# A change to a kernel

A Trainium2 kernel in raw Bass. Each change is traced through the code before it is run; then its result is given, and at the end why.

## The inputs

From the reference program:

~~~python
D_MODEL = 1024
BATCH = 1
SEQ = 256
DEPTH = 1
DEC_BATCH = 8
DEC_SEQ = 8
PAST_LEN = 2048
PAGE_SIZE = 128
HG_W = D_MODEL // 2
HG_DK = 128
HG_DV = 128
HG_H = HG_W // HG_DK
HG_CHUNK = 64
RW_W = D_MODEL - HG_W
RW_N = 64
RW_H = RW_W // RW_N
RW_DECAY_LORA = 64
RW_A_LORA = 64
RW_G_LORA = 128
HG_COLS = 2 * HG_H * HG_DK + 2 * HG_H * HG_DV
RW_COLS = 3 * RW_W + RW_DECAY_LORA + RW_A_LORA + RW_G_LORA
MIX_W = HG_H * HG_DV + RW_W
N_EXPERTS = 32
TOP_K = 4
D_FF = D_MODEL
SWIGLU_LIMIT = 7.0
SWIGLU_ALPHA = 1.702
MOE_BLOCK = 128
NORM_EPS = 1e-6
RW_GN_EPS = 64e-5
kernel_name = "hymba_style_hgrn2_rwkv7_moe_step"
F32 = jnp.float32
_drawn_inputs = setup_inputs
def setup_inputs(seed: int = 0) -> dict:
    key = jax.random.key(seed)
    keys = jax.random.split(key, 32)
    ks = iter([keys[j] for j in range(32)])
    def nrm(shape, s):
        return jax.random.normal(next(ks), shape, F32) * s
    L = DEPTH
    return {
        "x_prompt": nrm((BATCH, SEQ, D_MODEL), 1.0),
        "x_sample": nrm((DEC_BATCH, DEC_SEQ, D_MODEL), 1.0),
        "state_hgrn": nrm((L, DEC_BATCH, HG_H, HG_DK, HG_DV), 0.5),
        "state_rwkv": nrm((L, DEC_BATCH, RW_H, RW_N, RW_N), 0.2),
        "state_shift": nrm((L, DEC_BATCH, D_MODEL), 1.0),
        "norm_mix": 1.0 + nrm((L, D_MODEL), 0.05),
        "w_in": nrm((L, D_MODEL, HG_COLS + RW_COLS), D_MODEL ** -0.5),
        "lb_logits": nrm((L + 1, HG_H * HG_DK), 1.0),
        "hg_norm_w": 1.0 + nrm((L, HG_DV), 0.05),
        "rw_mu": jax.random.uniform(next(ks), (L, RW_COLS), F32, 0.0, 1.0),
        "rw_w0": nrm((L, RW_W), 0.5),
        "rw_w2": nrm((L, RW_DECAY_LORA, RW_W), 0.1),
        "rw_a0": nrm((L, RW_W), 0.1),
        "rw_a2": nrm((L, RW_A_LORA, RW_W), 0.1),
        "rw_g2": nrm((L, RW_G_LORA, RW_W), RW_G_LORA ** -0.5),
        "rw_k_k": 0.85 + nrm((L, RW_W), 0.05),
        "rw_k_a": 1.0 + nrm((L, RW_W), 0.05),
        "rw_r_k": nrm((L, RW_H, RW_N), 0.1),
        "rw_lnx_w": 1.0 + nrm((L, RW_W), 0.05),
        "rw_lnx_b": nrm((L, RW_W), 0.01),
        "w_out": nrm((L, MIX_W, D_MODEL), MIX_W ** -0.5),
        "norm_ffn": 1.0 + nrm((L, D_MODEL), 0.05),
        "w_router": nrm((L, D_MODEL, N_EXPERTS), D_MODEL ** -0.5),
        "b_router": nrm((L, N_EXPERTS), 0.01),
        "w_gate_up": nrm((L, N_EXPERTS, D_MODEL, 2 * D_FF), D_MODEL ** -0.5),
        "b_gate_up": nrm((L, N_EXPERTS, 2 * D_FF), 0.01),
        "w_down": nrm((L, N_EXPERTS, D_FF, D_MODEL), D_FF ** -0.5),
        "b_down": nrm((L, N_EXPERTS, D_MODEL), 0.01),
        "norm_final": 1.0 + nrm((D_MODEL,), 0.05),
    }
def setup_inputs(seed=0):
    import zlib
    import numpy as np
    out = dict(_drawn_inputs(seed))
    spreads = {}
    factors = {'rw_k_k': 3.363, 'b_gate_up': 8.0, 'b_down': 8.0}
    for name, (base, spread) in spreads.items():
        noise = np.random.default_rng([zlib.crc32(name.encode()), seed]).standard_normal(out[name].shape)
        drawn = base * np.exp(spread * noise) if base else spread * noise
        out[name] = __import__('jax').numpy.asarray(drawn.astype(out[name].dtype))
    for name, factor in factors.items():
        out[name] = (out[name] * factor).astype(out[name].dtype)
    return out
~~~

## The kernel

This version passes the check below. Parts that the changes do not touch are left out, as marked.

~~~python
import math
from contextlib import ExitStack
import concourse.bass as bass
from concourse import mybir
P = 128
F32 = mybir.dt.float32
F32R = mybir.dt.float32r
I32 = mybir.dt.int32
U32 = mybir.dt.uint32
ALU = mybir.AluOpType
ACT = mybir.ActivationFunctionType
AX = mybir.AxisListType
DM = 1024
KT = DM // P
NP_, NS, TS = 256, 8, 8
NT = NP_ + NS * TS
NTP = NT + NS
TOFF, TN = [0, 128, 256], [128, 128, 64]
HGH, RWH, RN = 4, 8, 64
# ... lines 20 to 22 left out
NE, TOPK, DFF = 32, 4, 1024
CAP = 64
# ... lines 25 to 29 left out
NPAIR, NQUAD = NE // 2, NE // 4
NGU, NDN, NWS = 4, 2, 8
TORD = (2, 0, 1)
# ... lines 33 to 54 left out
PROJ = proj_tiles()
VTILES = range(8, 12)
def psum_units():
    u, turn, ends = [], [0], []
    def add(stage, n=1, at=None, ended=True):
        k = sum(1 for s, _, _ in u if s == stage)
        for i in range(n):
            if at is None:
                u.append((stage, k + i, turn[0] % 8))
                turn[0] += 1
            else:
                u.append((stage, k + i, at[i]))
            if ended:
                ends.append((stage, k + i))
    def end(stage, k):
        ends.append((stage, k))
# ... lines 71 to 93 left out
        for stage, o in (("wpre", 0), ("apre", 4)):
# ... lines 95 to 147 left out
    add("proj", ended=False)
# ... lines 149 to 155 stand in the diff
    turn[0] += 4
# ... lines 157 to 174 left out
    end("S0", 0)
    end("S0", 1)
# ... lines 177 to 188 stand in the diff
    add("yc", 1, (6,))
# ... lines 190 to 219 left out
    return out + [("down", NE - 1, j) for j in range(NDN)]
# ... lines 221 to 227 stand in the diff
    slot, before, had, n = [], [], {}, 0
# ... lines 229 to 254 left out
    before, had = [], {}
# ... lines 256 to 260 left out
def build(nc, A, O):
    ctx = ExitStack()
    with ctx:
        def sb(name, shape, dt=F32):
            return ctx.enter_context(nc.sbuf_tensor(name, shape, dt))
        sems = {}
        def S(name):
            if name not in sems:
                sems[name] = ctx.enter_context(nc.semaphore(name))
            return sems[name]
        def later(name, n, dt):
            return ctx.enter_context(nc.sbuf_tensor(name, [P, n], dt, side="right"))
        with nc.sbuf_tensor("hTb", [P, KT * NTP], F32, side="right") as hTb, \
                nc.sbuf_tensor("lor", [P, 6 * P], F32, side="right") as lorb:
# ... lines 275 to 281 left out
        def at(o, n):
            return ring[:, o:o + n]
# ... lines 284 to 290 left out
        rr, rk, rv, rg, rs, ra, rkk, rbon = (marr(i) for i in range(5, 13))
# ... lines 292 to 295 left out
        hT = hTb[:, :].rearrange("p (c t) -> p c t", t=NTP)
# ... lines 297 to 300 left out
        TCOL = [0, 320, 224]
        TROW = [TCOL[0] + NE, TCOL[1], TCOL[2] + NE]
        ones = sb("ones", [P, P])
# ... lines 304 to 324 left out
        st = sb("st", [P, 16])
# ... lines 326 to 333 left out
        banks = [ctx.enter_context(nc.psum_tensor(f"bank{i}", [P, 512], F32)) for i in range(8)]
        def U(stage, k):
            return DONE[stage, k - 1]
        def bank(stage, i):
            return banks[BANK[UPOS[stage, i]]]
        ITOK, CBASE = 12288, 16384
# ... lines 340 to 348 left out
        ks, qp = xx
# ... lines 350 to 360 left out
        K_, Rb_, Rk_ = quart(at(K0, W5)), quart(at(CBASE + W5, W5)), quart(at(CBASE + 2 * W5, W5))
        lvl_tmp = at(K0, 1280)
        qm = at(K0, 2304)
        qmd = qm.rearrange("p (j q x) -> p j q x", j=HGH, q=NS)[:, :, :, 0:TS]
        hosx = at(K0 + 2304, 256).rearrange("p (y v) -> p y v", v=P)
        vtok = at(K0 + W5, 1024).rearrange("p (a d) -> p a d", d=512)
        vtoks = at(K0 + W5 + 1024, 256).rearrange("p (j v) -> p j v", v=RN)
        btok = hTb[:, 0:1024].rearrange("p (a d) -> p a d", d=512)
        ktok = hTb[:, 1024:2048].rearrange("p (a d) -> p a d", d=512)
        bks = lor[:, :, :].rearrange("p a t -> p (a t)")[:, 0:512].rearrange("p (s j v) -> p s j v", s=2, v=RN)
# ... lines 371 to 381 stand in the diff
        s0t = [t.rearrange("p (b j c v) -> p b j c v", b=2, j=4, c=2) for t in (mix[:, 3 * W5:3 * W5 + 1024], at(A0, 1024))]
        um = [at(ITOK + 512 * j, 512).rearrange("p (b v) -> p b v", b=NS) for j in range(4)]
# ... lines 384 to 402 left out
        accT = [mix[:, 0:1024], mix[:, 1024:2048], mix[:, 2048:2560]]
# ... lines 404 to 418 left out
        xg = [mix[:, X0 + 2048:X0 + 4096], mix[:, X0:X0 + 2048]]
        gain, gain2, gain_row = xg[0][:, 0:DM], xg[0][:, DM:DM + 512], xg[0][0:1, DM:2 * DM]
        rawf, lorf = raw[:, :, :].rearrange("p a t -> p (a t)"), lor[:, :, :].rearrange("p a t -> p (a t)")
        sel = [mix[:, X0 + 4096:X0 + 4352], mix[:, X0 + 4352:X0 + 4608], rawf[:, 384:640]]
        selg = rawf[:, 0:384].rearrange("p (a n s) -> p a n s", n=2, s=CAP)
# ... lines 424 to 442 left out
        yrow = [ring[:, 0:DM], ring[:, DM:2 * DM], ring[:, 2 * DM:2 * DM + 512]]
# ... lines 444 to 457 left out
        def _(sync):
# ... lines 459 to 504 left out
            sync.wait_ge(S("unit_filled"), U("proj", 28))
# ... lines 506 to 512 stand in the diff
            load(h[:, 1, :], xp[0, P:2 * P, :], "x_in")
# ... lines 514 to 579 left out
            outs = O[1].rearrange("b t d -> (b t) d")
# ... lines 581 to 590 stand in the diff
            def link(ins):
                n[0] += 1
                ins.then_inc(S("pool_chain"), 1)
                pool.wait_ge(S("pool_chain"), n[0])
# ... lines 595 to 598 left out
            g.memset(ones[:, :], 1.0).then_inc(S("ident_ready"), 1)
# ... lines 600 to 648 left out
# ... lines 649 to 655 stand in the diff
            pool.wait_ge(S("hs2_ready"), 1)
            pool.dma_start(O[2][0, 0].rearrange("h k v -> k h v"), hs[:, :, :]).then_inc(S("hgrn_out"), 16)
# ... lines 658 to 669 stand in the diff
            pool.wait_ge(S("pst_ready"), 1)
            pool.dma_start(O[3][0, 0].rearrange("h v k -> v h k"), pout[:, :].rearrange("p (h k) -> p h k", k=RN))\
                .then_inc(S("prompt_state_out"), 16)
            ors = O[6][0].rearrange("(b c) h v k -> c v b h k", c=2)
            for q in range(4):
                pool.wait_ge(S("sout_ready"), q + 1)
# ... lines 676 to 681 stand in the diff
            pool.wait_ge(S("hgrn_out"), 16 * (NS + 1))
        @block.tensor
        def _(pe):
            mm = nc.tensor.matmul
            def free(stage, i):
# ... lines 687 to 693 stand in the diff
                ins.then_inc(S("unit_filled"), 1)
            pe.wait_ge(S("ident_ready"), 1)
            def turn_rows(tile_, c_):
                tn_ = 72 if tile_ == 2 else P
                last_ = nc.tensor.transpose(bank("hT", c_)[:, P * tile_:P * tile_ + tn_], h[0:tn_, tile_, P * c_:P * c_ + P],
                                            ident[0:tn_, 0:tn_])
# ... lines 700 to 702 left out
            filled(nc.tensor.transpose(bank("nmT", 0)[:, 0:KT], prow[0:KT, :], ident[0:KT, 0:KT]), "nmT")
# ... lines 704 to 709 left out
            def proj_part(n_, c0, c1):
                j, chunk, k = PROJ[n_]
                if c0 == 0:
                    pe.wait_ge(S(f"ring{chunk % NSLOT}"), 16 * (chunk // NSLOT + 1))
                    free("proj", n_)
                b_, nn = bank("proj", n_), NTP if j >= 16 else NT
                if j in VTILES:
                    w_ = slot(chunk)
                    for o_ in range(2):
                        for c in range(KT):
                            if k == 0:
                                last_ = mm(b_[:, 256 * o_:256 * o_ + 256], hT[:, c, P * o_:P * o_ + P], w_[:, c, :], start=(c == 0), stop=(c == KT - 1))
                            elif o_ == 0:
                                for p_ in range(2):
                                    last_ = mm(b_[64 * p_:64 * p_ + 64, 0:P], hT[:, c, NP_:NT], w_[:, c, P * p_:P * p_ + P], start=(c == 0), stop=(c == KT - 1))
                    filled(last_, "proj")
                    return
                for c in range(c0, c1):
                    if n_ == 0:
                        pe.wait_ge(S(("hT_ready", "hTo_lb_ready")[c % 2]), c // 2 + 1)
                        if c == 4:
                            pe.wait_ge(S("w00_bdr_in"), 16)
                    if n_ == 1:
                        pe.wait_ge(S("hT_ready"), KT // 2 + c + 1)
                    last_ = mm(b_[:, 0:nn], slot(chunk)[:, c, P * k:P * k + P], hT[:, c, 0:nn], start=(c == 0), stop=(c == KT - 1))
                    if n_ == 0 and c < KT - 1:
                        last_.then_inc(S("raw_ho_part"), 1)
                if c1 == KT:
                    filled(last_, "proj")
# ... lines 739 to 778 left out
            filled(nc.tensor.transpose(bank("params", 0)[:, 0:NPAR], prow[0:NPAR, :], ident[0:NPAR, 0:NPAR]), "params")
# ... lines 780 to 856 left out
            for half, b in enumerate((b0, b1)):
                t0 = P + 64 * half
                for j in range(4):
                    last = mm(b[:, 256 + 64 * j:320 + 64 * j], hs[:, j, :], qp[:, j, t0:t0 + 64], start=False, stop=True,
                              skip_group_check=True)
# ... lines 862 to 868 stand in the diff
                    for part in range(2):
# ... lines 870 to 903 left out
            def half(x):
                return slice(64 * x, 64 * x + 64)
# ... lines 906 to 942 left out
            def far(a_, p_):
                return 1 - a_ if p_ else a_
# ... lines 945 to 958 stand in the diff
# ... lines 959 to 1007 left out
            proj_part(27, 4, KT)
# ... lines 1009 to 1039 stand in the diff
            proj_part(29, 0, 4)
# ... lines 1041 to 1043 left out
            for j in range(4):
                for p in range(2):
# ... lines 1046 to 1055 stand in the diff
            b = [free("R0", 0), free("R0", 1)]
# ... lines 1057 to 1065 left out
            for s, src in enumerate((ra, rk)):
                for j in range(4):
                    for p in range(2):
                        o = 256 * s + 64 * j
                        last = mm(b[half(p), o:o + 64], src[half(p), j, NP_:NT], ident[half(p), half(p)], start=True, stop=True)
# ... lines 1071 to 1080 stand in the diff
                for j_ in range(4):
# ... lines 1082 to 1115 left out
            for x in range(8):
                for a in (1, 0):
                    for p in range(2):
                        last = mm(b[a][half(p), half(x)], UW[half(a), p, x // 4, x % 4, 64:128], btok[half(a), x // 4, head(x, p)],
# ... lines 1120 to 1136 stand in the diff
                        x_ = 4 * tile_ + j_
                        last_ = mm(bY_[tile_][half(p_), half(4 * a_ + j_)], sS[c][half(p_), j_, :], Qt[a_][half(p_), x_, :],
                                   start=False, stop=True, skip_group_check=True)
                last_.then_inc(S("y_chained"), 1)
            def out_part(x, c0, c1):
                tile_, half_ = XO[x]
                tn_, to_ = TN[tile_], TOFF[tile_]
                if c0 == 0:
                    free("xo", x)
                    pe.wait_ge(S("mix_hg"), 1)
                    pe.wait_ge(S("x0_wo0_in"), 32)
                if c1 > 4:
                    pe.wait_ge(S("x1_wo1_in"), 32)
                    pe.wait_ge(S("mix_rw"), TORD.index(tile_) + 1)
                for c_ in range(c0, c1):
                    lhs_ = hq[:, c_, to_:to_ + tn_] if c_ < 4 else yy[tile_][:, c_ - 4, :]
                    for h_ in ((0, 1) if tile_ == 2 else (half_,)):
                        o_ = bank("xo", x)[64 * h_:64 * h_ + 64, :] if tile_ == 2 else bank("xo", x)[:, :]
                        last_ = mm(o_, lhs_, wo[c_ // 4][:, c_ % 4, 512 * h_:512 * h_ + 512],
                                   start=(c_ == 0), stop=(c_ == KT - 1))
                if c1 == KT:
                    filled(last_, "xo")
            def centered(n_):
                tile_ = TORD[n_]
                if tile_ < 2:
                    pe.wait_ge(S("Y_ready"), tile_ + 1)
                else:
                    pe.wait_ge(S("Ys_ready"), 1)
                b_ = free("yc", n_)
                filled(mm(b_[:, 0:4 * TN[tile_]], center[:, :], tiled(yyf, tile_), start=True, stop=True), "yc")
# ... lines 1167 to 1259 left out
            def own_values(swap):
                for j_ in range(4):
                    for k_ in range(2):
                        for a_ in range(2):
                            tile_, r_ = a_ ^ swap, half(a_)
                            for p_ in range(2):
                                o_ = bY_[tile_][half(p_), half(4 * a_ + j_)]
# ... lines 1267 to 1272 left out
                            if (j_, k_) == (3, 1):
                                if swap == 0:
                                    last_.then_inc(S("y_part"), 1)
# ... lines 1276 to 1290 stand in the diff
            centered(2)
# ... lines 1292 to 1370 left out
            def down(e, j):
                w = arrived("down", e, j)
                if PLACE["down", e, j] == FIRST:
# ... lines 1374 to 1389 stand in the diff
                tile_, half = OUT[u]
# ... lines 1391 to 1395 left out
            def whole_rows(o, u, l_, y_, r, start, stop):
                tile_, half = OUT[u]
                tn_ = TN[tile_]
                for g in ((0, 1) if tile_ == 2 else (half,)):
                    o_ = o[64 * g:64 * g + 64, :] if tile_ == 2 else o[:, :]
# ... lines 1401 to 1404 left out
            def scatter(p, u):
                if p + u == 0:
                    pe.wait_ge(S("gateT_ready"), 1)
                if u == 0:
                    pe.wait_ge(S("scat_ready"), p + 1)
                    pe.wait_ge(S("y_read"), 2 * p + 2)
                elif u > 1:
                    pe.wait_ge(S("acc_added"), 5 * p + u - 1)
                o = bY[u % 2]
                last_ = split_rows(o, u, both, p > 0)
                if p == 0:
                    tile_, half = OUT[u]
                    tn_, to_ = TN[tile_], TOFF[tile_]
                    for g in ((0, 1) if tile_ == 2 else (half,)):
                        o_ = o[64 * g:64 * g + 64, :] if tile_ == 2 else o[:, :]
                        last_ = mm(o_, gateT[:, to_:to_ + tn_], bdr[:, 512 * g:512 * g + 512], start=False, stop=True,
                                   skip_group_check=True)
                last_.then_inc(S("scattered"), 1)
# ... lines 1423 to 1457 left out
            def sample_states(q):
                if q < 2:
                    pe.wait_ge(S("xg_ready"), 3 + q)
# ... lines 1461 to 1466 left out
            def gates_turned():
                pe.wait_ge(S("sout_ready"), 4)
                pe.wait_ge(S("gates_done"), 3)
                for tile_ in range(3):
# ... lines 1471 to 1488 stand in the diff
                    up(e, c)
# ... lines 1490 to 1494 left out
                        gates_turned()
# ... lines 1496 to 1503 stand in the diff
                        spread_gain(GAIN.index((e, c)))
# ... lines 1505 to 1564 left out
            last_e, last_p = NE - 1, NPAIR - 1
            pe.wait_ge(S("gu_read"), 2 * last_e)
            up_chunks(last_e, 0, KT)
            pe.wait_ge(S("h1_ready"), last_e)
# ... lines 1569 to 1575 stand in the diff
            def last_down(j_, half_):
                if half_:
                    pe.wait_ge(S(("mid_in", "end_in")[j_]), 32)
                w_ = wslot[SLOT[PLACE["down", last_e, j_]]] if half_ else arrived("down", last_e, j_)
                last_ = down_part(last_e % 2, j_, w_, last_e % 2, bGT, 2 * half_, 2 * half_ + 2)
                if half_:
                    last_.then_inc(S("w_used"), 1)
            last_down(0, 0)
            last_down(0, 1)
            pe.wait_ge(S("scat_ready"), NPAIR)
            pe.wait_ge(S("y_read"), last_e)
            pe.wait_ge(S("xg_ready"), NE + 3)
            pe.wait_ge(S("gates_out"), NPAIR)
            split_rows(ends[0], 0, even, False, (0,)).then_inc(S("scattered"), 1)
# ... lines 1590 to 1601 stand in the diff
# ... lines 1602 to 1607 left out
        def _(act):
            a = nc.scalar.activation
            cp = nc.scalar.copy
            def wait_filled(stage, i):
                act.wait_ge(S("unit_filled"), U(stage, i + 1))
                return bank(stage, i)
            def ready(ins, stage):
                ins.then_inc(S(f"{stage}_ready"), 1)
# ... lines 1616 to 1633 left out
            for c in range(1, KT, 2):
                b = wait_filled("hT", c)
                cp(hT[:, c, NT:NTP], b[:, NT:NTP])
                a(hT[:, c, 0:NT], b[:, 0:NT], ACT.Copy, scale=pcol("nm", c)).then_inc(S("hTo_lb_ready"), 1)
            act.wait_ge(S("params_ready"), 5)
            a(der[:, 0:4], der[:, 0:4], ACT.Sigmoid).then_inc(S("hTo_lb_ready"), 1)
            def state_tokens(stage, dst, dsts):
                for tile_ in range(2):
                    ready(cp(dst[:, tile_, :], wait_filled(stage, tile_)[:, :]), stage)
                ready(cp(dsts[:, :, :], wait_filled(stage, 2)[:, 0:256].rearrange("p (j v) -> p j v", v=P)), stage)
            def masked(jj):
                if jj:
                    act.wait_ge(S("unit_filled"), U("hsend", 4))
# ... lines 1647 to 1657 stand in the diff
                if 12 <= j < 16 or j < 4:
                    if nraw >= 2:
                        act.wait_ge(S("raw_used"), nraw - 1)
                    dst = hq if j < 4 else hg
# ... lines 1662 to 1729 left out
                if n == 23:
# ... lines 1731 to 1737 left out
                    for q in range(4):
                        b = wait_filled("s0t", q)
                        if q == 2:
                            act.wait_ge(S("unit_filled"), U("hos", 2))
                        ready(cp(s0t[q // 2][:, q % 2].rearrange("p j c v -> p (j c v)"), b[:, :]), "s0t")
                if 24 <= n < 28:
                    for q in (2 * n - 48, 2 * n - 47):
                        for jx in range(HGH):
                            o, t0 = hs0[:, q, jx, :], NP_ + TS * q + TS - 1
                            ins = a(o, o, ACT.Copy, scale=hf[:, jx, t0:t0 + 1])
                    ins.then_inc(S("hs0_decayed"), 1)
                if n == 27:
# ... lines 1750 to 1759 stand in the diff
# ... lines 1760 to 1762 left out
            for p in range(2):
                b, o = wait_filled("R0", p)[:, :].rearrange("p (x v) -> p x v", v=RN), RA[:, p, :, :, 0:64].rearrange("p a j x -> p (a j) x")
# ... lines 1765 to 1792 left out
                src_ = bank("Y0", tile)[:, :].rearrange("p (a j t) -> p j a t", a=2, j=4)
                ready(cp(yy[tile].rearrange("p j (a t) -> p j a t", a=2), src_), "Y")
# ... lines 1795 to 1808 left out
                a(rs1[0:tn, tile, 1:2], rs1[0:tn, tile, 0:1], ACT.Sqrt, scale=1.0 / DM, bias=epst[0:tn, 0:1]).then_inc(S("rms"), 1)
# ... lines 1810 to 1862 left out
            def gain_out(x, o):
                act.wait_ge(S("gathered"), NE + x + 1)
                ready(cp(o, banks[5][:, :]), "xg")
# ... lines 1866 to 1879 left out
            def gates_out(p):
# ... lines 1881 to 1887 stand in the diff
                t0, t1, t2 = (b[:, TROW[x]:TROW[x] + TN[x]] for x in range(3))
# ... lines 1889 to 1897 left out
            def expert(e):
# ... lines 1899 to 1931 left out
# ... lines 1932 to 1941 stand in the diff
# ... lines 1942 to 1950 left out
            a(yhi[0:64, 1, :], banks[3][0:64, :], ACT.Copy, scale=gc[0:64, 1:2]).then_inc(S("y_read"), 1)
            def squares(tile, n, col):
                act.wait_ge(S("yres_done"), n)
                a(junk2[:, 0:accT[tile].shape[1]], accT[tile], ACT.Square, accum_out=st[:, col:col + 1]).then_inc(S("ssq"), 1)
            def root(dst, src):
                a(dst, src, ACT.Sqrt, scale=1.0 / DM, bias=epst[:, 0:1]).then_inc(S("rms"), 1)
# ... lines 1957 to 1962 left out
            root(st[:, 6:7], st[:, 6:7])
# ... lines 1964 to 1969 stand in the diff
            n = [0]
            def link(ins):
                n[0] += 1
                ins.then_inc(S("dve_chain"), 1)
                dve.wait_ge(S("dve_chain"), n[0])
            def signal(ins, name):
                ins.then_inc(S(name), 1)
            def wait_filled(stage, i):
                dve.wait_ge(S("unit_filled"), U(stage, i + 1))
                return bank(stage, i)
# ... lines 1980 to 1983 left out
            v.tensor_copy(par[:, 0:KT], wait_filled("nmT", 0)[:, 0:KT]).then_inc(S("params_ready"), 1)
# ... lines 1985 to 1997 left out
            v.tensor_copy(rrow[:, 0:NT], wait_filled("bc", 0)[:, 0:NT]).then_inc(S("params_ready"), 1)
            v.tensor_copy(par[:, KT:NPAR], wait_filled("params", 0)[:, KT:NPAR]).then_inc(S("params_ready"), 1)
# ... lines 2000 to 2163 left out
            def spread(k, x):
                return rep(mC[:, k, :], 8 if x < 2 else 4)
            def held(stage, k, x):
                return wait_filled(stage, k)[:, 0:512 if x < 2 else 256].rearrange("p (x t) -> p x t", t=64)
# ... lines 2168 to 2178 stand in the diff
                for x in range(PARTS[i]):
                    src = held("Z", upto(i - 1) + x, x)
                    signal(v.tensor_tensor(Z_[x], src, spread(i + 1, x), ALU.mult), "Z_ready")
            def take_w(i):
# ... lines 2183 to 2189 stand in the diff
            def take_t(i):
# ... lines 2191 to 2197 stand in the diff
                        v.tensor_tensor(T_[x][0:64], T_[x][0:64], src[64:128], ALU.add)
# ... lines 2199 to 2279 left out
                src = bank("S0", a)[:, 256 * tile:256 * tile + 256].rearrange("p (j v) -> p j v", v=RN)
# ... lines 2281 to 2362 left out
            def select_gates(p):
                if p:
                    dve.wait_ge(S("selg_turned"), p)
                for tile_ in range(3):
                    tn_ = TN[tile_]
                    for x in range(2):
                        k = 2 * p + x
                        last_ = v.tensor_scalar(selg[0:tn_, tile_, x, :], iota[0:tn_, 0:CAP], rnk[0:tn_, tile_, k:k + 1], None, ALU.is_equal)
                signal(last_, "selg_ready")
# ... lines 2372 to 2456 left out
            def gate_columns(p):
                dve.wait_ge(S("scat_ready"), p + 1)
# ... lines 2459 to 2465 stand in the diff
                        ins = v.tensor_reduce(gc[64 * y:64 * y + 64, x:x + 1], b[r, k:k + 449:224], AX.X, ALU.add)
# ... lines 2467 to 2486 left out
            def expert(e):
# ... lines 2488 to 2524 left out
                if e % 2 and e > 1:
                    p = (e - 3) // 2
# ... lines 2527 to 2536 stand in the diff
            select_gates(0)
# ... lines 2538 to 2543 left out
            v.tensor_scalar(yhi[64:128, 0, :], banks[3][64:128, :], gc[64:128, 1:2], None, ALU.mult).then_inc(S("y_read"), 1)
            for u in range(5):
# ... lines 2546 to 2557 stand in the diff
_OUTS = [(1, NP_, DM), (NS, TS, DM), (1, 1, HGH, P, P), (1, 1, RWH, RN, RN), (1, 1, DM),
# ... lines 2559 to 2565 left out
    arrays, ins = {}, {}
# ... lines 2567 to 2569 left out
        ins[name] = nc.dram_tensor(f"in_{name}", a.shape, _mybir.dt.from_np(a.dtype), kind="ExternalInput").ap()
# ... lines 2571 to 2574 left out
~~~

## The check

Each version is built for the chip and then run in the instruction-level simulator with its race detector on. The run must end, and the outputs must be finite and agree with the reference within bounds. A version can fail by a data race, a semaphore race, a deadlock, NaN or inf, wrong values, a read of memory that it has not written, or a refusal by the build. The simulator fills memory that was never written with NaN and refuses most reads of bytes that still belong to an earlier tile.

## Change 1, to the kernel above

~~~diff
--- before.py
+++ after.py
@@ -149,7 +149,6 @@
     add("T", 2)
     add("Us")
     add("gRk", 3)
-    add("Yt", 2, (3, 7))
     end("proj", 29)
     add("Z", 2, (5, 6))
     add("atok", 2, (4, 3))
@@ -177,12 +176,10 @@
     add("Q", 2, (0, 1))
     add("sendl", 1, (2,))
     add("sendh", 1, (5,))
-    add("Y0", 2, (6, 7), ended=False)
+    add("Y0", 2, (6, 7))
     add("yc", 1, (2,))
-    end("Y0", 0)
-    end("Y0", 1)
+    u.append(("xo", 1, 0))
     add("var", 1, (5,))
-    u.append(("xo", 1, 0))
     add("yc", 1, (1,))
     u.append(("xo", 2, 3))
     add("var", 1, (4,))
@@ -221,7 +218,7 @@
 PIECES = weight_pieces()
 PLACE = {x: k for k, x in enumerate(PIECES)}
 EW = 8
-WIDE = range(PLACE["up", EW + 2, 0], PLACE["up", NE - 1, 0])
+WIDE = range(PLACE["up", EW + 2, 0], PLACE["up", NE - 2, 0])
 ONCE = (8, 17, 26, 35, 44, 53)
 FIRST = 9
 def piece_slots():
@@ -371,11 +368,14 @@
         us = at(K0 + 2 * W5, 256).rearrange("p (j t) -> p j t", t=64)
         rRs = at(K0 + 2 * W5 + 256, 256).rearrange("p (j v) -> p j v", v=RN)
         assert K0 + 2 * W5 + 512 <= RING
-        yts = rRs
+        yts = lorb[:, 512:768].rearrange("p (j v) -> p j v", v=RN)
         def query(j, q):
             return at(6144 + 512 * j + 64 * q, 64)
         def own_query(j):
             return at(6144 + 512 * j, 576).rearrange("p (q x) -> p q x", q=NS)[:, :, 0:TS]
+        def own_read(j, part):
+            o = 6144 + 512 * j + (256 if part else 32)
+            return at(o, 288).rearrange("p (q x) -> p q x", q=4)[:, :, 0:TS]
         RA = at(4096, 2048).rearrange("p (g a j x) -> p g a j x", g=2, a=2, x=P)
         UW = at(6144, 2048).rearrange("p (g a j x) -> p g a j x", g=2, a=2, x=P)
         s0raw = at(6144, 2048).rearrange("p (b h k) -> p b h k", b=4, h=RWH)
@@ -506,7 +506,7 @@
             load(wo[0], w_out[:, 0:4, :], "x0_wo0_in")
             bg = A["b_gate_up"][0].rearrange("e (c f) -> (e c) f", c=2)
             sync.wait_ge(S("hgrn_out"), 16 * (NS + 1))
-            sync.wait_ge(S("unit_filled"), U("S0", 2))
+            sync.wait_ge(S("unit_filled"), U("Y0", 2))
             load(wo[1], w_out[:, 4:8, :], "x1_wo1_in")
             load(h[0:64, 2, :], xs.rearrange("b t d -> (b t) d"), "x_in")
             load(h[:, 0, :], xp[0, 0:P, :], "x_in")
@@ -581,10 +581,12 @@
             sync.wait_ge(S("y_done"), 1)
             for g in range(2):
                 sync.dma_start(outs[:, 512 * g:512 * g + 512], yrow[2][64 * g:64 * g + 64, :]).then_inc(S("y_out"), 16)
-            for tile in range(2):
-                sync.wait_ge(S("y_done"), tile + 2)
-                sync.dma_start(O[0][0, P * tile:P * tile + P, :], yrow[tile]).then_inc(S("y_out"), 16)
-            sync.wait_ge(S("y_out"), 64)
+            sync.wait_ge(S("y_done"), 2)
+            sync.wait_ge(S("y_right"), 1)
+            sync.dma_start(O[0][0, 0:P, :], yrow[0]).then_inc(S("y_out"), 16)
+            sync.wait_ge(S("y_done"), 3)
+            sync.dma_start(O[0][0, P:2 * P, 0:512], yrow[1][:, 0:512]).then_inc(S("y_out"), 16)
+            sync.wait_ge(S("y_out"), 80)
         @block.gpsimd
         def _(pool):
             n = [0]
@@ -649,7 +651,7 @@
             g.tensor_copy(iota[:, :], iotai[:, :]).then_inc(S("consts_ready"), 1)
             link(g.memset(qm, 0.0))
             pool.wait_ge(S("qp_ready"), 1)
-            g.tensor_copy(qmd, qp[:, :, NP_:NT].rearrange("p j (q t) -> p j q t", t=TS)).then_inc(S("qm_ready"), 1)
+            g.tensor_copy(qmd, qp[:, :, NP_:NT].rearrange("p j (q t) -> p j q t", t=TS)).then_inc(S("qm_gain_ready"), 1)
             pool.wait_ge(S("rw_ready"), 1)
             g.tensor_copy(hx[:, 0:2 * W5].rearrange("p (x t) -> p x t", t=64), mC[:, 6:7, :].broadcast_to([P, 2 * W5 // 64, 64]))\
                 .then_inc(S("eye_ready"), 1)
@@ -658,12 +660,11 @@
             pool.wait_ge(S("unit_filled"), U("s0t", 4))
             link(g.memset(at(6144, 2048), 0.0))
             for j in range(4):
-                ins = g.tensor_copy(own_query(j), rkk[:, j, NP_:NT].rearrange("p (q t) -> p q t", t=TS))
-            ins.then_inc(S("qm_ready"), 1)
-            pool.wait_ge(S("unit_filled"), U("Rs", 2))
-            for j in range(4):
-                ins = g.tensor_copy(own_query(j), rr[:, j, NP_:NT].rearrange("p (q t) -> p q t", t=TS))
-            ins.then_inc(S("qm_ready"), 1)
+                g.tensor_copy(own_query(j), rkk[:, j, NP_:NT].rearrange("p (q t) -> p q t", t=TS))
+                for part in range(2):
+                    t0 = NP_ + 32 * part
+                    ins = g.tensor_copy(own_read(j, part), rr[:, j, t0:t0 + 32].rearrange("p (q t) -> p q t", t=TS))
+            ins.then_inc(S("qm_gain_ready"), 1)
             pool.wait_ge(S("hsend_ready"), 8)
             for b in range(NS):
                 pool.dma_start(O[5][0, b].rearrange("h k v -> k h v"), hs0[:, b]).then_inc(S("hgrn_out"), 16)
@@ -676,6 +677,10 @@
                 for c in range(2):
                     pool.dma_start(ors[c][:, q], sout[q][64 * c:64 * c + 64].rearrange("p j (h k) -> p (j h) k", h=2))\
                         .then_inc(S("rwkv_out"), 16)
+            pool.wait_ge(S("xg_ready"), NE + 2)
+            for tile in range(2):
+                pool.wait_ge(S("yres_done"), 2 * tile + 3)
+                g.tensor_tensor(yrow[tile][:, 512:DM], accT[tile][:, 512:DM], gain[:, 512:DM], ALU.mult).then_inc(S("qm_gain_ready"), 1)
             pool.wait_ge(S("shift_out"), 16 * (NS + 1))
             pool.wait_ge(S("prompt_state_out"), 16)
             pool.wait_ge(S("rwkv_out"), 128)
@@ -687,7 +692,8 @@
                 n_ = UPOS[stage, i]
                 if BEFORE[n_] is not None:
                     s, k, _ = UNITS[BEFORE[n_]]
-                    s, k = {"nmT": ("params", 1), "bc": ("params", 2), "params": ("params", 3), "hT": (("hT", "hTo_lb")[k % 2], k // 2), "S0": ("S", k + 2), "Y0": ("Y", k), "xo": ("xo", k + 1)}.get(s, (s, k))
+                    s, k = {"nmT": ("params", 1), "bc": ("params", 2), "params": ("params", 3), "gN": ("gram", k), "gT": ("gram", k + 3),
+                         "gK": ("gram", k + 6), "gRb": ("gram", k + 9), "gRk": ("gram", k + 12), "hT": (("hT", "hTo_lb")[k % 2], k // 2), "S0": ("S", k + 2), "Y0": ("Y", k), "xo": ("xo", k + 1)}.get(s, (s, k))
                     pe.wait_ge(S(f"{s}_ready"), k + 1)
                 return banks[BANK[n_]]
             def filled(ins, stage):
@@ -862,7 +868,7 @@
                 filled(last, "ho")
             proj_part(22, 4, 6)
             pe.wait_ge(S("hs0_in"), 16)
-            pe.wait_ge(S("qm_ready"), 1)
+            pe.wait_ge(S("qm_gain_ready"), 1)
             b = free("hosa", 0)
             for y in range(2):
                 for q4 in range(NS // 2):
@@ -945,14 +951,14 @@
             def make_z(i):
                 if i == 0:
                     pe.wait_ge(S("gM_ready"), 3)
-                    pe.wait_ge(S("gN_ready"), 3)
+                    pe.wait_ge(S("gram_ready"), 3)
                 else:
                     pe.wait_ge(S("W_ready"), upto(i - 1))
                 product("Z", i, M_, W_, own, far)
             def make_w(i):
                 pe.wait_ge(S("Z_ready"), upto(i))
                 if i == 0:
-                    pe.wait_ge(S("gT_ready"), 3)
+                    pe.wait_ge(S("gram_ready"), 6)
                 else:
                     pe.wait_ge(S("T_ready"), upto(i - 1))
                 product("W", i, T_, Z_, far, own)
@@ -1009,31 +1015,35 @@
             make_t(2)
             pe.wait_ge(S("raw_used"), 18)
             tokens("vtok", rv)
-            proj_part(28, 0, 3)
+            proj_part(28, 0, 2)
             make_z(3)
             pe.wait_ge(S("s0t_ready"), 4)
-            pe.wait_ge(S("qm_ready"), 2)
-            def state_products(b_, j0, stage=None):
+            pe.wait_ge(S("qm_gain_ready"), 2)
+            def state_products(b_, j0):
                 for q_ in range(NS):
+                    o_ = P * (q_ // 4) + 64 * (j0 // 2)
                     for j_ in (j0, j0 + 1):
                         for p_ in range(2):
-                            last_ = mm(b_[j_ % 2][half(p_ ^ (j_ % 2)), half(j_ // 2)], query(j_, q_)[half(p_), :],
+                            last_ = mm(b_[j_ % 2][half(p_ ^ (j_ % 2)), o_:o_ + 64], query(j_, q_)[half(p_), :],
                                        s0t[q_ // 4][half(p_), (q_ // 2) % 2, j_, q_ % 2, :], start=(j0 == 0 and q_ == 0), stop=False,
                                        skip_group_check=True)
-                        if stage and (j0, q_) == (2, NS - 1):
-                            filled(last_, stage)
+                if j0:
+                    last_.then_inc(S("reads_filled"), 1)
             b = [free("Rs", 0), free("Rs", 1)]
             state_products(b, 0)
-            proj_part(28, 3, 6)
+            proj_part(28, 2, 4)
             state_products(b, 2)
-            proj_part(28, 6, KT)
+            proj_part(28, 4, KT)
             make_w(3)
-            pe.wait_ge(S("gK_ready"), 3)
+            pe.wait_ge(S("gram_ready"), 9)
             pe.wait_ge(S("vtok_ready"), 3)
+            pe.wait_ge(S("Yt_ready"), 1)
             for j in range(4):
-                for p in range(2):
-                    last = mm(b[j % 2][half(p ^ (j % 2)), half(j // 2)], K_[2][half(p), j, :], vtoks[half(p), j, :], start=False,
-                              stop=True, skip_group_check=True)
+                for part in range(2):
+                    for p in range(2):
+                        r, o = 64 * (p ^ (j % 2)) + 32 * part, P * part + 64 * (j // 2)
+                        last = mm(b[j % 2][r:r + 32, o:o + 64], K_[2][half(p), j, 32 * part:32 * part + 32], vtoks[half(p), j, :],
+                                  start=False, stop=True, skip_group_check=True)
                 if j > 1:
                     filled(last, "Rs")
             state_update(0)
@@ -1046,10 +1056,6 @@
                     last = mm(b[half(p), half(j)], W_[2][half(p), j, :], rRs[half(p), j, :], start=True, stop=True)
             filled(last, "Us")
             gram("gRk", rk, rr)
-            pe.wait_ge(S("qm_ready"), 3)
-            b = [free("Yt", 0), free("Yt", 1)]
-            for j0 in (0, 2):
-                state_products(b, j0, "Yt")
             proj_part(29, 4, KT)
             make_z(4)
             tokens("atok", rkk, 2)
@@ -1071,10 +1077,9 @@
             filled(last, "bks")
             state_update(1)
             make_w(4)
-            pe.wait_ge(S("gRb_ready"), 3)
-            pe.wait_ge(S("gRk_ready"), 3)
+            pe.wait_ge(S("gram_ready"), 12)
+            pe.wait_ge(S("gram_ready"), 15)
             pe.wait_ge(S("Us_ready"), 1)
-            pe.wait_ge(S("Yt_ready"), 2)
             b = free("Ys", 0)
             def turn_tokens(stage, src, tile_):
                 b_ = free(stage, tile_)
@@ -1120,17 +1125,20 @@
                                   start=True, stop=True)
                     if x == 7:
                         filled(last, "C")
-            def chain(c):
+            def chain_state(c):
                 tile_, a_ = c // 2, c % 2
                 pe.wait_ge(S("S_ready"), c)
                 pe.wait_ge(S("C_ready"), min(c, 2))
-                pe.wait_ge(S("unit_filled"), U("Y0", 2))
+                pe.wait_ge(S("unit_filled"), U("S0", 2))
                 for j_ in range(4):
                     for p_ in range(2):
                         x_ = 4 * tile_ + j_
                         last_ = mm(bS[a_][half(p_), half(x_)], CI[a_][half(p_), x_, :], sS[c][half(p_), j_, :],
                                    start=False, stop=True, skip_group_check=True)
                 last_.then_inc(S("chained"), 1)
+            def chain_values(c):
+                tile_, a_ = c // 2, c % 2
+                pe.wait_ge(S("unit_filled"), U("Y0", 2))
                 pe.wait_ge(S("Q_ready"), min(c, 2))
                 for j_ in range(4):
                     for p_ in range(2):
@@ -1276,15 +1284,18 @@
                                 else:
                                     filled(last_, "Y0")
             own_values(0)
-            centered(0)
+            chain_state(1)
             pe.wait_ge(S("y_part"), 2)
             own_values(1)
-            chain(1)
+            centered(0)
+            chain_values(1)
+            out_part(1, 0, 2)
             variance(0)
-            out_part(1, 0, 2)
-            chain(2)
+            chain_state(2)
+            chain_values(2)
             out_part(1, 2, 4)
-            chain(3)
+            chain_state(3)
+            chain_values(3)
             centered(1)
             out_part(2, 0, 4)
             variance(1)
@@ -1374,16 +1385,18 @@
                     pe.wait_ge(S("mid_in"), 16)
                     pe.wait_ge(S("end_in"), 16)
                 down_part(e % 2, j, w, e % 2).then_inc(S("w_used"), 1)
-            def turn_slots(p):
+            def turn_slots(p, b_=bY[0]):
                 pe.wait_ge(S("selg_ready"), p + 1)
-                if p:
+                if p == NPAIR - 1:
+                    pe.wait_ge(S("xg_ready"), NE + 2)
+                elif p:
                     pe.wait_ge(S("acc_added"), 5 * p)
                 else:
                     pe.wait_ge(S("sout_ready"), 4)
                     pe.wait_ge(S("gates_done"), 3)
                 for tile_ in range(3):
                     tn_ = TN[tile_]
-                    last_ = mm(bY[0][:, TCOL[tile_]:TCOL[tile_] + tn_ + NE], selg[0:tn_, tile_, :, :].rearrange("p n s -> p (n s)"),
+                    last_ = mm(b_[:, TCOL[tile_]:TCOL[tile_] + tn_ + NE], selg[0:tn_, tile_, :, :].rearrange("p n s -> p (n s)"),
                                turned[tile_][0:tn_, :], start=True, stop=True)
                 last_.then_inc(S("selg_turned"), 1)
             def split_rows(o, u, r, stop, gs_=None):
@@ -1471,18 +1484,14 @@
                     tn_ = TN[tile_]
                     last_ = nc.tensor.transpose(bY[1][0:NE, TOFF[tile_]:TOFF[tile_] + tn_], gate[tile_][0:tn_, :], ident[0:tn_, 0:tn_])
                 last_.then_inc(S("sout_turned"), 1)
-            GAIN = [(NE - 3, 7), (NE - 2, 3), (NE - 2, 7)]
+            GAIN = [(NE - 3, 7), (NE - 2, 3)]
             def spread_gain(x):
                 pe.wait_ge(S("gain_in"), 32)
                 pe.wait_ge(S("xg_ready"), NE + x)
-                if x < 2:
-                    last_ = mm(bX[:, :], ones[0:1, :], gain_row[:, 512 * x:512 * x + 512], start=True, stop=True)
-                else:
-                    for g in range(2):
-                        last_ = mm(bX[64 * g:64 * g + 64, :], ones[0:1, 0:64], gain_row[:, 512 * g:512 * g + 512], start=True, stop=True)
+                last_ = mm(bX[:, :], ones[0:1, :], gain_row[:, 512 * x:512 * x + 512], start=True, stop=True)
                 last_.then_inc(S("gathered"), 1)
             def up_chunks(e, c0, c1):
-                q, part, p = e // 4, e % 4, (e - 3) // 2
+                q, part, p, lag = e // 4, e % 4, (e - 3) // 2, 1 if e == NE - 1 else 2
                 for c in range(c0, c1):
                     if part == 0 and c % 2 == 0:
                         pe.wait_ge(S("xg_ready"), 4 * q + c // 2 + 1)
@@ -1496,8 +1505,10 @@
                     if e % 2 and e > 1:
                         if c == 0 and e == 3:
                             pe.wait_ge(S("w00_bdr_in"), 32)
-                        if 2 <= c <= 6:
-                            scatter(p, c - 2)
+                        if 0 <= c - lag <= 4:
+                            scatter(p, c - lag)
+                    if (e, c) == (NE - 1, 0):
+                        turn_slots(NPAIR - 1, bX)
                     if 0 < e < NE - 3 and c == (2 if part == 0 else 7):
                         gather((e + 3) // 4, (e + 3) % 4)
                     if (e, c) in GAIN:
@@ -1569,7 +1580,6 @@
             pe.wait_ge(S("y_read"), last_e - 1)
             down(last_e - 1, 0)
             turn_up(last_e)
-            turn_slots(last_p)
             down(last_e - 1, 1)
             ends = (bX, bY[0], bY[1], bG, bU)
             pe.wait_ge(S("h1_ready"), NE)
@@ -1590,12 +1600,12 @@
             for u in (1, 2):
                 split_rows(ends[u], u, even, False)
             last_down(1, 0)
-            last_down(1, 1)
             pe.wait_ge(S("scattered"), 5 * NPAIR - 4)
             split_rows(ends[0], 0, even, False, (1,))
             for u in (3, 4):
                 last = split_rows(ends[u], u, even, False)
             last.then_inc(S("scattered"), 1)
+            last_down(1, 1)
             pe.wait_ge(S("scattered"), 5 * NPAIR - 3)
             pe.wait_ge(S("y_read"), NE + 1)
             for u in range(5):
@@ -1647,11 +1657,13 @@
                 for b_ in range(NS):
                     ins_ = a(imask[:, b_, :], itoks[:, jj, :], ACT.Copy, scale=seqm[:, b_:b_ + 1])
                 ins_.then_inc(S("imask_ready"), 1)
-            def uncrossed(stage, dst):
-                b_ = [wait_filled(stage, x_)[:, 0:P].rearrange("p (j v) -> p j v", v=RN) for x_ in range(2)]
-                ready(cp(dst[:, 0:4:2, :], b_[0]), stage)
-                cp(dst[0:64, 1:4:2, :], b_[1][64:128])
-                ready(cp(dst[64:128, 1:4:2, :], b_[1][0:64]), stage)
+            def own_rows(e, dst, swap):
+                b_ = bank("Rs", e)
+                for part_ in range(2):
+                    for p_ in range(2):
+                        r_, to_ = 64 * (p_ ^ e) + 32 * (part_ ^ swap), 64 * p_ + 32 * part_
+                        ins_ = cp(dst[to_:to_ + 32, e:4:2, :], b_[r_:r_ + 32, P * part_:P * part_ + P].rearrange("p (j v) -> p j v", v=RN))
+                return ins_
             nraw = 0
             for n, (j, _, _) in enumerate(PROJ):
                 b = wait_filled("proj", n)
@@ -1750,10 +1762,14 @@
                     for tile in range(2):
                         ready(cp(vtok[:, tile, :], wait_filled("vtok", tile)[:, :]), "vtok")
                     ready(cp(vtoks[:, :, :], wait_filled("vtok", 2)[:, 0:256].rearrange("p (j v) -> p j v", v=RN)), "vtok")
+                    act.wait_ge(S("reads_filled"), 1)
+                    own_rows(0, yts, 1)
+                    ready(own_rows(1, yts, 1), "Yt")
                 if n == 28:
-                    uncrossed("Rs", rRs)
+                    for e in range(2):
+                        wait_filled("Rs", e)
+                        ready(own_rows(e, rRs, 0), "Rs")
                     ready(cp(us[:, :, :], wait_filled("Us", 0)[:, 0:256].rearrange("p (j v) -> p j v", v=RN)), "Us")
-                    uncrossed("Yt", yts)
             masked(1)
             for tile in range(2):
                 b = wait_filled("atok", tile)[:, :].rearrange("p (j g x) -> p g j x", j=4, g=2)
@@ -1881,7 +1897,7 @@
                 act.wait_ge(S("selg_turned"), p + 1)
                 if p:
                     act.wait_ge(S("scattered"), 5 * p)
-                b = banks[6]
+                b = banks[5 if p == NPAIR - 1 else 6]
                 if p == 0:
                     a(scatr[:, 0, NT:NT + 64], b[:, 0:64], ACT.Copy, scale=0.0)
                     a(scatr[:, 1, NT - 64:NT], b[:, 0:64], ACT.Copy, scale=0.0)
@@ -1932,10 +1948,11 @@
                 if e == NE - 2:
                     gain_out(0, gain[:, 0:512])
                     gain_out(1, gain[:, 512:DM])
+                    act.wait_ge(S("xg_ready"), NE + 2)
+                    cp(gain2[0:64, :], gain[0:64, 0:512])
+                    ready(cp(gain2[64:P, :], gain[64:P, 512:DM]), "xg")
                 if e:
                     up_out(e)
-                if e == NE - 2:
-                    gain_out(2, gain2)
                 if e % 2 and e < NE - 1:
                     gates_out(e // 2)
                 sigmoid(e)
@@ -1964,6 +1981,12 @@
             squares(1, 5, 7)
             act.wait_ge(S("ssq"), 9)
             root(st[:, 7:8], st[:, 7:8])
+            for tile in range(2):
+                act.wait_ge(S("scale_ready"), tile + 2)
+                act.wait_ge(S("qm_gain_ready"), 4 + tile)
+                a(yrow[tile][:, 512:DM], yrow[tile][:, 512:DM], ACT.Copy, scale=st[:, 6 + tile:7 + tile]).then_inc(S("y_right"), 1)
+            act.wait_ge(S("y_right"), 2)
+            act.dma_start(O[0][0, P:2 * P, 512:DM], yrow[1][:, 512:DM]).then_inc(S("y_out"), 16)
         @block.vector
         def _(dve):
             v = nc.vector
@@ -2168,11 +2191,11 @@
             def set_on_eye(stage, dst, mask):
                 for x in range(3):
                     src = held(stage, x, x)
-                    signal(v.copy_predicated(dst[x], spread(mask, x).bitcast(I32), src), f"{stage}_ready")
+                    signal(v.copy_predicated(dst[x], spread(mask, x).bitcast(I32), src), "gram_ready")
             def set_masked(stage, dst, mask, mask8):
                 for x in range(3):
                     src = held(stage, x, x)
-                    signal(v.tensor_tensor(dst[x], src, spread(mask if x < 2 else mask8, x), ALU.mult), f"{stage}_ready")
+                    signal(v.tensor_tensor(dst[x], src, spread(mask if x < 2 else mask8, x), ALU.mult), "gram_ready")
             def take_z(i):
                 if i:
                     dve.wait_ge(S("unit_filled"), U("T", upto(i - 1)))
@@ -2183,7 +2206,7 @@
                 if i:
                     dve.wait_ge(S("W_ready"), upto(i - 1))
                 else:
-                    dve.wait_ge(S("gN_ready"), 3)
+                    dve.wait_ge(S("gram_ready"), 3)
                 for x in range(PARTS[i]):
                     src = held("W", upto(i - 1) + x, x)
                     signal(v.tensor_tensor(W_[x], W_[x], src, ALU.add), "W_ready")
@@ -2191,7 +2214,7 @@
                 if i:
                     dve.wait_ge(S("T_ready"), upto(i - 1))
                 else:
-                    dve.wait_ge(S("gT_ready"), 3)
+                    dve.wait_ge(S("gram_ready"), 6)
                 for x in range(PARTS[i]):
                     src = held("T", upto(i - 1) + x, x)
                     if x == 1:
@@ -2459,7 +2482,7 @@
                 if p:
                     dve.wait_ge(S("y_high"), 2 * p)
                     dve.wait_ge(S("y_read"), 2 * p)
-                b = banks[6]
+                b = banks[5 if p == NPAIR - 1 else 6]
                 for x in range(2):
                     r, k = slice(64 * x, 64 * x + 64), 2 * p + x
                     for y in range(2):
@@ -2527,10 +2550,13 @@
                     if p:
                         dve.wait_ge(S("acc_added"), 5 * p)
                     add_rows(p)
-                    select_gates(p + 1)
+                    if e < NE - 1:
+                        select_gates(p + 1)
                 if e % 4 == 0 and 0 < e // 4 < NQUAD - 1:
                     select(e // 4 + 1)
                 swiglu(e)
+                if e == NE - 2:
+                    select_gates(NPAIR - 1)
                 if e % 2:
                     gate_columns(e // 2)
             dve.wait_ge(S("gates_done"), 3)
@@ -2546,12 +2572,18 @@
                 dve.wait_ge(S("scattered"), 5 * NPAIR - 2 + u)
                 v.tensor_tensor(acc_part(u), acc_part(u), banks[(5, 6, 7, 0, 1)[u]][:, :], ALU.add).then_inc(S("yres_done"), 1)
             dve.wait_ge(S("xg_ready"), NE + 3)
+            def scales(k, col):
+                dve.wait_ge(S("rms"), 5 + k)
+                v.reciprocal(st[:, col:col + 1], st[:, col:col + 1]).then_inc(S("scale_ready"), 1)
+            scales(0, 9)
+            scales(1, 6)
             for k, (tile, col) in enumerate(((2, 9), (0, 6), (1, 7))):
-                dve.wait_ge(S("rms"), 5 + k)
+                if k == 2:
+                    scales(2, 7)
                 r = st[:, col:col + 1]
-                link(v.reciprocal(r, r))
-                signal(v.scalar_tensor_tensor(out=yrow[tile], in0=accT[tile], scalar=r, in1=gain2 if tile == 2 else gain,
-                                              op0=ALU.mult, op1=ALU.mult), "y_done")
+                dve.wait_ge(S("scale_ready"), k + 1)
+                signal(v.scalar_tensor_tensor(out=yrow[tile][:, 0:512], in0=accT[tile][:, 0:512], scalar=r,
+                                              in1=gain2 if tile == 2 else gain[:, 0:512], op0=ALU.mult, op1=ALU.mult), "y_done")
 _INS = ["x_prompt", "x_sample", "state_hgrn", "state_rwkv", "state_shift", "norm_mix", "w_in", "lb_logits", "hg_norm_w",
         "rw_mu", "rw_w0", "rw_w2", "rw_a0", "rw_a2", "rw_g2", "rw_k_k", "rw_k_a", "rw_r_k", "rw_lnx_w", "rw_lnx_b",
         "w_out", "norm_ffn", "w_router", "b_router", "w_gate_up", "b_gate_up", "w_down", "b_down", "norm_final"]
~~~

### Trace

1. Hunks in order:
- Units: `Yt` goes, `Y0` ends normally, `xo` 1 moves ahead of `var`.
- `WIDE` ends earlier.
- `yts` moves to `lorb[:, 512:768]`, and `own_read` is new on ring 6144 and up.
- The sync load of `wo[1]` waits on `Y0`. The output stores are split, and `y_out` goes to 80.
- Pool: `qm_ready` becomes `qm_gain_ready`, reads are copied beside queries, and gain multiplies are added at the tail.
- PE: the semaphores of five gram stages (`gN`, `gT`, `gK`, `gRb`, `gRk`) merge into `gram_ready`. `Rs` carries queries and reads, signalled by `reads_filled`. The chain splits in two. The last `turn_slots` uses bank 5, the third gain spread goes, and `last_down(1,1)` moves.
- ACT: `own_rows`, a `gain2` copy, and tail scaling with `y_right`.
- DVE: merged signals, an earlier last `select_gates`, `scale_ready`, and half-width output rows.

2. Layout of `own_read`. Query q of `own_query(j)` starts at 72q, and window `query(j, q)` starts at 64q, so the query holds columns 8q to 8q+7. Reads of part 0 start at 32+72q, which is window column 32+8q. For q=3 that is offset 248, window column 56. Reads of part 1 start at 256+72(q-4), so q=4 gives column 0 and q=7 gives offset 472, column 24. Queries for q=4..7 hold columns 32 to 63, so nothing overlaps. The last `own_read` view ends at 6144+1536+256+224 = 8160. The memset is ordered first by `link`.

3. Output of `state_products`. `o_ = P * (q_ // 4) + 64 * (j0 // 2)` gives columns 0/128 for j0=0 and 64/192 for j0=2. Does the missing start at q=4 matter? The start matmuls at q=0 clear the has_written bits over the bank and the quadrants they write, per the Trainium skill's PSUM page. The first write at columns 128 and up then overwrites, and later ones add. The value rows for part 0 are 0–31 at columns 0–127, and for part 1 rows 32–63 at 128–255. `own_rows(…, 0)` takes row `32*part_` with column `P*part_`. With swap 1 it takes the opposite row group. Both agree with step 2.

4. Can ACT read `Rs` while PE writes it? ACT waits `reads_filled` 1, incremented by the last j0=2 matmul. PE writes the K_ products only after `pe.wait_ge(S("Yt_ready"), 1)`, which `ready(own_rows(1, yts, 1), "Yt")` supplies after both banks are copied. One ACT increment meets the one wait. The K_ products add only to rows `32*part` at column `P*part`, the value blocks. ACT's place after proj 27 waits for `vtok`, which PE issues before the state products, so no cycle appears there.

5. Reads of the new `yts`: `bks` uses columns 0 to 511 of `lor`, so 512 to 767 is beside it. The removed `Yt_ready` 2 wait is replaced by the wait of 1 and by `Us_ready`, whose ACT copy comes later in ACT's order. Other users of `lor` lie in lines left out.

6. `gram_ready` thresholds: three parts per stage, five stages, 3/6/9/12/15. Every printed increment comes from DVE through `set_on_eye` or `set_masked`. The call order is left out, while the `free` map assumes N, T, K, Rb, Rk. Nothing printed contradicts it.

7. Chain split: `chain_state(1)` waits `U("S0", 2)`, and `chain_values` waits `U("Y0", 2)`. `own_values(1)` ends with filled `Y0` before `chain_values(1)`. For c=2 and c=3, state comes before values and each value pass increments `y_chained`. The order holds as printed.

8. Gain: `GAIN` now has two entries, giving `gathered` NE+1 and NE+2. ACT's `gain_out` calls raise `xg` to NE+2, then the `gain2` copy makes it NE+3. DVE and PE waits of NE+3 are met. `turn_slots(NPAIR-1, bX)` waits NE+2, so bank 5 has been read out by then. The copies from `gain` wait on the same NE+2 first, which orders ACT's own read after write.

9. Tail stores: `y_out` gets 2 from tile 2, one for `yrow[0]`, one for the left half of `yrow[1]`, and one from ACT, so 5 × 16 = 80. The sum matches the wait, provided ACT reaches its DMA.

10. Does ACT reach it? Count `qm_gain_ready` over Pool:
- `g.tensor_copy(qmd, …)` makes 1.
- `ins.then_inc(S("qm_gain_ready"), 1)` sits outside the `for j` loop and runs once, making 2.
- The old third increment, after `pool.wait_ge(S("unit_filled"), U("Rs", 2))`, is removed.
- The gain multiplies for tile 0 and tile 1 make 3 and 4.

11. Against that, ACT runs `act.wait_ge(S("qm_gain_ready"), 4 + tile)`. Tile 0 needs 4, and tile 1 needs 5. Could a left-out line add one? The name appears nowhere in the version before, where it was `qm_ready` with three increments, all in the diff. Left-out lines are unchanged, and a `qm_gain_ready` increment there would have to predate the rename. PE only waits for it at 1 and 2. So the maximum is 4.

12. Follow the consequence. At tile 0, Pool reaches 4 after `yres_done` 5, which does not depend on ACT's tail, so ACT passes late and writes `yrow[0]`; `y_right` is 1. At tile 1 ACT waits for 5 for ever. `y_right` never reaches 2, the ACT DMA is never issued, and sync's `y_out` stops at 64 against 80.

13. Remaining places. Pool's gain multiply writes ring columns in `yrow` after `yres_done` 3. The DVE add behind that count follows PE's final sums, and `last_down(1,1)` is issued ahead of them, so the last weight reads are ordered before it. The `scale_ready` waits at 1 to 3 match three reciprocals. ACT waits for 2 and 3, after `rms` on its own queue. DVE's `scales(2, 7)` needs ACT's third root, which precedes ACT's new loop, so no cycle lies there. Pool's operands are all in SBUF, which is legal.

14. Weighing. The new read layout, the bank sharing and the gain path close on their lines. The count of `qm_gain_ready` does not: four increments meet a wait for five on every schedule, at the end of the kernel. A race hidden in the left-out lines might be met earlier, but nothing printed shows one. The forecast is a hang in ACT's final loop, with sync stuck on `y_out`.

Verdict before the run: it deadlocks (chance of passing: 3 in 100).

### Result

The version deadlocked.

~~~text
DeadlockException: Deadlock detected!
simulate(): machine quiescent with 6 timeline(s) still parked — deadlock:
  The program has branches, so an instruction said to be still to come may never run.
  Core 0: ACT is stuck at I-7270 (Activation, kernel.py:1987): qm_gain_ready (Sem141) is 4 and must be >= 5. Everything found on this core that adds to it has run; PL I-642 (TensorTensor, kernel.py:683) is the last in program order.
  Core 0: SP is stuck at I-9218 (UnconditionalBranch, just after kernel.py:588): y_out (Sem135) is 64 and must be >= 80. ACT I-7272 (DMACopy, kernel.py:1989) would add 16, but comes 1 instruction after I-7270, where ACT is stuck.
  Core 0: PL is stuck at I-9232 (EventSemaphore): barrier_Pool_Activation_PE_DVE_SP_gather (Sem96) is 2 and must be >= 4. SP I-9229 (Drain, just after kernel.py:588) would add 1, but comes 1 instruction after I-9218, where SP is stuck; 1 more instruction would add to it.
  Core 0: DVE is stuck at I-9228 (EventSemaphore, just after kernel.py:2585): barrier_Pool_Activation_PE_DVE_SP_release (Sem97) is 0 and must be >= 1. PL I-9233 (EventSemaphore) would add 4, but comes 1 instruction after I-9232, where PL is stuck.
  Core 0: PE is stuck at I-9226 (EventSemaphore, just after kernel.py:1615): barrier_Pool_Activation_PE_DVE_SP_release (Sem97) is 0 and must be >= 1. PL I-9233 (EventSemaphore) would add 4, but comes 1 instruction after I-9232, where PL is stuck.
~~~

## Trying a fix

Steps 10 to 12 found it. The message has ACT at kernel.py:1987 waiting for `qm_gain_ready` 5 with the value at 4 and every Pool increment run; SP's `y_out` at 64 of 80 follows. The wait has to be `3 + tile`, because the two gain products make counts 3 and 4.

~~~diff
--- before.py
+++ after.py
@@ -1984,5 +1984,5 @@
             for tile in range(2):
                 act.wait_ge(S("scale_ready"), tile + 2)
-                act.wait_ge(S("qm_gain_ready"), 4 + tile)
+                act.wait_ge(S("qm_gain_ready"), 3 + tile)
                 a(yrow[tile][:, 512:DM], yrow[tile][:, 512:DM], ACT.Copy, scale=st[:, 6 + tile:7 + tile]).then_inc(S("y_right"), 1)
             act.wait_ge(S("y_right"), 2)
~~~

Tile 0 now waits for the first gain product and tile 1 for the second, so ACT scales each right half once it is written, issues its store, and `y_out` reaches 80. All increments come from Pool in order, so the count of 3 is unambiguous. The risk is a wrong value or race that the hang hid, such as in the shared `Rs` bank or the `gain2` copy. The printed lines show none, so passing is likely. Chance of passing: 93 in 100.

The patched version passed the check.

The run confirms that waits of 3 and 4 end the stall and that nothing the hang hid fails the check; the patched version was not run on a chip. The patch cures the fault: each scaling waits for its own tile's product. It gives up no part of the change and adds no order, and tile 0 no longer waits for tile 1's product. The change's other hunks passed together, so none is proven alone.

## Why change 1 failed

A `wait_ge` for more than all of a semaphore's increments add up to never passes; the rule comes from the code and the message. Before the change every wait on `qm_ready` was at most its three increments, and the scaling loop on ACT did not exist. A chip would be expected to hang there too: the Trainium skill's page "Debugging Trainium Hangs" lists an unsatisfiable semaphore wait as a cause of hangs (not run).

The trace in hindsight. Steps 10, 11 and 12 decided it, and they hold. Step 11 inferred from the rename that no left-out line adds to the semaphore, and the message bears this out. Step 5 left other users of `lor` open, and step 6 left the DVE call order open; the patched version passed the check with those lines unchanged.

To carry over. When a change adds, drops or renames increments of a counting semaphore, or changes a wait on it, list every increment with its running total and match each wait to the one it means, including waits written as a base plus a loop index.
